# A change to a kernel

A Trainium2 kernel in raw Bass. Each change is traced through the code before it is run; then its result is given, and at the end why.

## The inputs

From the reference program:

~~~python
D_MODEL = 1024
BATCH = 1
SEQ = 256
DEPTH = 1
DEC_BATCH = 8
DEC_SEQ = 1
PAST_LEN = 2048
PAGE_SIZE = 128
HEAD_DIM = 64
ATTN_WIDTH = D_MODEL // 2
ATTN_HEADS = ATTN_WIDTH // HEAD_DIM
IDX_HEADS = 8
IDX_DIM = 64
TOPK_MAX = 256
Q_BLOCK = 128
POOL_WIDTH = D_MODEL - ATTN_WIDTH
POOL_WINDOWS = (2, 4, 8, 16)
POOL_GROUPS = len(POOL_WINDOWS)
POOL_CG = POOL_WIDTH // POOL_GROUPS
POOL_MAX = max(POOL_WINDOWS)
MIX_WIDTH = ATTN_WIDTH + POOL_WIDTH
IN_SPLITS = (ATTN_WIDTH, HEAD_DIM, HEAD_DIM, POOL_WIDTH, IDX_HEADS * IDX_DIM, IDX_DIM, IDX_HEADS)
IN_WIDTH = sum(IN_SPLITS)
N_MEM = 256
MEM_HEADS = 4
MEM_HEAD_DIM = D_MODEL // 8
N_EXPERTS = 32
TOP_K = 4
D_FF = D_MODEL
SWIGLU_LIMIT = 7.0
SWIGLU_ALPHA = 1.702
ROPE_THETA = 10000.0
EPS = 1e-6
NEG = -1e30
kernel_name = 'hymba_dsa_pool_moe_decode_step'
~~~

The reference program's inputs, by name, type and shape:

~~~text
x_prompt: float32 [1, 256, 1024]
x_sample: float32 [8, 1, 1024]
mem_prompt: float32 [1, 256, 1024]
cache_k: float32 [1, 160, 128, 64]
cache_v: float32 [1, 160, 128, 64]
cache_idx_k: float32 [1, 160, 128, 64]
state_pool: float32 [1, 8, 15, 512]
cache_mem_k: float32 [1, 8, 256, 4, 128]
cache_mem_v: float32 [1, 8, 256, 4, 128]
page_table: int32 [8, 16]
norm_mix: float32 [1, 1024]
w_in: float32 [1, 1024, 1736]
pool_w: float32 [1, 4, 128, 128]
pool_scale: float32 [1, 512]
w_o: float32 [1, 1024, 1024]
norm_mem: float32 [1, 1024]
w_mq: float32 [1, 1024, 4, 128]
w_mk: float32 [1, 1024, 4, 128]
w_mv: float32 [1, 1024, 4, 128]
w_mo: float32 [1, 4, 128, 1024]
norm_ffn: float32 [1, 1024]
router_w: float32 [1, 1024, 32]
router_b: float32 [1, 32]
w_up: float32 [1, 32, 1024, 2048]
b_up: float32 [1, 32, 2048]
w_down: float32 [1, 32, 1024, 1024]
b_down: float32 [1, 32, 1024]
norm_final: float32 [1024]
~~~

## The kernel

This version passes the check below. Parts that the changes do not touch are left out, as marked.

~~~python
from contextlib import ExitStack
import numpy as np
import concourse.bass as bass
from concourse import mybir
ALU = mybir.AluOpType
ACT = mybir.ActivationFunctionType
F32 = mybir.dt.float32
BF16 = mybir.dt.bfloat16
I32 = mybir.dt.int32
AX = mybir.AxisListType
P = 128
D = 1024
KD = D // P
TP = 256
# ... lines 15 to 17 left out
HD = 64
# ... lines 19 to 33 left out
NE = 32
# ... lines 35 to 43 left out
UNIT = 2048
BODY = 30
PARTS = 6
RING = 10
def shape_constants():
    c = {}
    p = np.arange(P)
    half = HD // 2
    inv = (10000.0 ** (-np.arange(half) / half)).astype(np.float32)
# ... lines 53 to 55 left out
    c["ident"] = np.eye(P)
    c["swap"] = np.eye(P)[p ^ half]
    c["cos"] = cos.T[p % half]
    c["sin"] = sin.T[p % half] * np.where(p % HD < half, -1.0, 1.0)[:, None]
# ... lines 60 to 113 left out
GROUPS = {
    "first": ["ident", "swap", "cos", "sin", "invcnt", "state_window", "block16", "steps", "head_of_row",
# ... lines 116 to 167 left out
def build(nc, ins, outs, consts, ybuf):
    (x_prompt, x_sample, mem_prompt, cache_k, cache_v, cache_idx_k, state_pool, cache_mem_k, cache_mem_v,
     page_table, norm_mix, w_in, pool_w, pool_scale, w_o, norm_mem, w_mq, w_mk, w_mv, w_mo, norm_ffn,
     router_w, router_b, w_up, b_up, w_down, b_down, norm_final) = ins
    (y_prompt, y_sample, new_k_p, new_v_p, new_idx_k_p, new_pool_p, new_mem_k_p, new_mem_v_p,
     new_k_s, new_v_s, new_idx_k_s, new_pool_s) = outs
    with ExitStack() as ctx:
        sems = {}
        def S(name):
            if name not in sems:
                sems[name] = ctx.enter_context(nc.semaphore(name))
            return sems[name]
# ... lines 180 to 215 left out
        ident = const("ident")
# ... lines 217 to 226 left out
        UT = misc(4, 16 + NT)
# ... lines 228 to 316 left out
        gate_b = at(temp_off, 512)
        sig_b = at(temp_off + 512, 512)
        act_b = stn
        actT = at(QB_off, 4, P)
# ... lines 321 to 352 left out
        def weights(use):
            return at(2 * (use % RING) * UNIT, 2 * UNIT)
# ... lines 355 to 358 left out
        outb_l = at(7 * UNIT, 512)
        psum = ctx.enter_context(nc.psum_tensor("psum", [P, 8 * 512], F32))
        banks = [psum[:, b * 512:(b + 1) * 512] for b in range(8)]
# ... lines 362 to 366 left out
        def take(pe, *job):
# ... lines 368 to 370 left out
            return banks[bank_of(n)]
# ... lines 372 to 375 left out
        def result(eng, *job):
            n = number[job]
            eng.wait_ge(S(f"filled{bank_of(n)}"), n // 8 + 1)
            return banks[bank_of(n)]
# ... lines 380 to 386 left out
        def by_sample(v, cols):
            return v[:, 0:288].rearrange("p (s x) -> p s x", s=2)[:, :, 0:128].rearrange(
                "p s (b j) -> p s b j", j=32)[:, :, :, cols]
        def spread_queries(eng, places):
            for src, off, col in ((qiT, home(12) + 3456, 8), (qT, QB_off, 0)):
                for o, lo in places:
                    eng.tensor_copy(by_sample(at(off, 288), slice(col + o, col + 8, 2))[lo:lo + 64],
                                    src[64 * o:64 * o + 64, :, TP:NT].rearrange("p h (s b) -> p s b h", s=2)
# ... lines 395 to 400 left out
        def store_keys(pool):
# ... lines 402 to 407 left out
            for t in range(2):
                rows = slice(t * P, (t + 1) * P)
# ... lines 410 to 431 left out
        def _(sp):
            def load(dst, src, name):
                sp.dma_start(dst, src).then_inc(S(name), 16)
# ... lines 435 to 452 left out
            for e in range(TS):
                sp.dma_start(ptab_v[e:P:TS, :], page_table.rearrange("b g -> g b"),
# ... lines 455 to 464 left out
            for o in range(2):
                wait_filled(sp, "sl", 3, o)
            load(w_mk_lo, w_mk_rows[:, 0:4, :], "w_mk_lo_in")
            load(w_mk_hi, w_mk_rows[:, 4:8, :], "w_mk_hi_in")
            for m in range(5, 9):
                wait_filled(sp, "z", m)
            load(w_mv_sb, w_mv[0].rearrange("(k p) h e -> p k (h e)", p=P), "w_mv_in")
            w_o_rows = w_o[0].rearrange("(k p) n -> p k n", p=P)
            wait_filled(sp, "mk", 1)
            load(w_o_sb[:, 6:8, :], w_o_rows[:, 6:8, :], "w_o_in")
            wait_filled(sp, "pw", 3)
            load(ybias[32:64, :], b_up[0, :, 0:D], "expert_bias_in")
            load(ybias[64:96, :], b_up[0, :, D:2 * D], "expert_bias_in")
            wait_filled(sp, "pv", 1)
            load(w_o_sb[:, 0:6, :], w_o_rows[:, 0:6, :], "w_o_in")
            wait_filled(sp, "spv")
            load(w_mq_sb, w_mq[0].rearrange("(k p) h e -> p k (h e)", p=P), "w_mq_in")
            load(at(group_at["late"], width["late"]), consts["late"], "late_tables_in")
            wait_filled(sp, "spo")
            load(km_raw, cache_mem_k[0].rearrange("b (t p) h e -> p b t (h e)", p=P), "km_in")
            load(w_mo_sb, w_mo[0].rearrange("h e n -> e h n"), "w_mo_in")
            wait_filled(sp, "wo", 7)
            load(vm, cache_mem_v[0].rearrange("b (t p) h e -> p b t (h e)", p=P), "vm_in")
            def load_half(use, e, half, name):
                o = use % PARTS - 4
                src = w_down[0, bass.ds(e, 1), o * 512:(o + 1) * 512, :].rearrange("o (p c) n -> p (o c) n", c=4)
                dst = weights(use).rearrange("p (c n) -> p c n", c=4)
                sp.dma_start(dst[:, 2 * half:2 * half + 2, :], src[:, 2 * half:2 * half + 2, :]).then_inc(S(name), 16)
# ... lines 493 to 499 stand in the diff
                else:
                    o = part - 4
                    src = w_down[0, bass.ds(e, 1), o * 512:(o + 1) * 512, :].rearrange("o (p c) n -> p (o c) n", c=4)
                    sp.dma_start(dst.rearrange("p (c n) -> p c n", c=4), src).then_inc(S(name), 16)
            def part_read(n, part):
                if part == 3:
                    sp.wait_ge(S("up_full"), n + 1)
                elif part == 5:
                    sp.wait_ge(S("down_full"), n + 1)
                else:
                    sp.wait_ge(S("part_read"), n * 4 + (part + 1 if part < 3 else 4))
            wait_filled(sp, "ckT", 15)
            for use in range(2):
                load_part(use, 0)
            wait_filled(sp, "sml")
            for use in range(2, 4):
                load_part(use, 0)
            wait_filled(sp, "smv", 1)
            for use in range(4, 6):
                load_part(use, 0)
            wait_filled(sp, "mpv", 3)
            sp.wait_ge(S("stored_small"), 16 * 11)
            load_part(6, 1)
            wait_filled(sp, "omt", 1)
            load_part(7, 1)
            wait_filled(sp, "mo", 7)
            load_part(8, 1)
            wait_filled(sp, "ss", 3)
            load_part(9, 1)
            sp.wait_ge(S("list_ready"), 3)
            loops = sp.value_load(n_loops[0:1, :], min_val=1, max_val=2)
            with sp.Fori(0, loops) as j:
                for use in range(BODY * PARTS):
                    n, later = use // PARTS, use + RING
                    if use == 0 or later % PARTS == 0:
                        e = sp.value_load(item_e[0:1, bass.ds(j * BODY + later // PARTS, 1)], min_val=0, max_val=NE - 1)
                    if use == 0:
                        sp.wait_ge(S("row_read"), j + 1)
                        load_half(later, e, 0, "slot0_in")
                        part_read(j * BODY, 0)
                        load_half(later, e, 1, "slot0_in")
                        continue
                    part_read(j * BODY + n, use % PARTS)
                    load_part(later, e)
            e = sp.value_load(item_e[0:1, bass.ds(loops * BODY + 1, 1)], min_val=0, max_val=NE - 1)
            sp.wait_ge(S("row_read"), loops + 1)
            load_half(RING, e, 0, "slot0_in")
            part_read(loops * BODY, 0)
            load_half(RING, e, 1, "slot0_in")
            part_read(loops * BODY, 1)
            load_half(RING + 1, e, 0, "slot1_in")
            load_half(RING + 1, e, 1, "last_half_in")
            part_read(loops * BODY, 2)
            load(gain_fin, norm_final.rearrange("(o d) -> o d", o=1).to_broadcast([P, D]), "gain_fin_in")
            for r in range(3):
                sp.wait_ge(S("y_ready"), r + 1)
                dst = y_prompt[0, r * P:(r + 1) * P, :] if r < 2 else y_sample.rearrange("b s d -> (b s) d")
                sp.dma_start(dst, ysb[0:ROWS[r], r, :]).then_inc(S("stored_y"), 16)
            sp.wait_ge(S("stored_y"), 48)
            sp.wait_ge(S("stored_state"), 16)
        @block.gpsimd
        def _(pool):
# ... lines 562 to 566 left out
            def gather(dst, cache, col, name):
                rows = cache[0].rearrange("n (q t) d -> (n q) (t d)", q=4)
                pool.indirect_dma_start(dst, None, rows, bass.IndirectOffsetOnAxis(ap=pidx[:, col:col + 1], axis=0)
# ... lines 570 to 573 left out
            def gather_values(n):
                rows = cache_v[0].rearrange("n (e t) d -> (n e) (t d)", e=8)
                pool.indirect_dma_start(V[:, n, :], None, rows, bass.IndirectOffsetOnAxis(ap=pidx_v[:, n:n + 1], axis=0)
# ... lines 577 to 593 left out
            for half in range(2):
                wait_filled(pool, "kt", 23 + 8 * half)
                for n in range(4 - 4 * half, 8 - 4 * half):
# ... lines 597 to 605 left out
            for g in range(4):
# ... lines 607 to 609 left out
                src = UT[:, g, 0:16 + TP]
                for n in range(g + 1):
                    d = 1 << n
                    lo = 2 * d - 1
                    dst = pool_a if n % 2 == 0 else pool_b
                    linked(pool.tensor_tensor(dst[:, lo:], src[:, lo:], src[:, lo - d:16 + TP - d], ALU.add))
                    src = dst
                pool.tensor_scalar(pooled[:, g, 16:TP], src[:, 32:16 + TP], 1.0 / POOL_W[g], None, ALU.mult)
                linked(pool.tensor_tensor(pooled[:, g, 0:16], src[:, 16:32], const("invcnt", 16)[:, g, :], ALU.mult))
# ... lines 619 to 638 left out
        def _(pe):
# ... lines 640 to 642 left out
            for n in range(9):
                pe.matmul(banks[bank_of(number["xT", KD - 1])][:, 0:P], ones, ones, start=True, stop=True)
            pe.wait_ge(S("ident_in"), 16)
            for t in range(3):
                pe.wait_ge(S(f"x_in{t}"), 16)
                r = ROWS[t]
                for k in range(KD):
                    b = banks[bank_of(number["xT", k])]
                    ins = pe.transpose(b[:, t * P:t * P + r], x_nat[0:r, t, k * P:(k + 1) * P], ident[0:r, 0:r])
                    if t == 2:
                        done(ins, "xT", k)
                if t == 0:
                    pe.wait_ge(S("gains_in"), 64)
                    b = banks[bank_of(number["xT", 0])]
                    pe.transpose(b[:, 384:412], gn[0:28, :], ident[0:28, 0:28])
# ... lines 658 to 714 left out
            def turn_keys(i):
                q = i // 8
                half = i // 4 % 2
                if i % 4 == 0:
                    pe.wait_ge(S(f"raw_{'ki'[half]}{q % 2}"), 16 * (q // 2 + 1))
                b = take(pe, "kt", i)
                for j in range(4):
                    pair = 4 * (i % 4) + j
                    ins = pe.transpose(b[:, j * P:(j + 1) * P],
                                       raw[q % 2][:, half, 2 * pair:2 * pair + 2, :].rearrange("p t d -> p (t d)"), ident)
                done(ins, "kt", i)
            def sample_logits(c):
# ... lines 727 to 729 left out
                for half, qq in enumerate((QB, QBI)):
                    for s in range(2):
                        for b4 in range(4):
                            n = 4 * s + b4
                            keys = KT[c % 2][:, half, n * NPG:(n + 1) * NPG, :].rearrange("p g t -> p (g t)")
                            for o in range(2):
                                rows = slice(64 * o, 64 * o + 64)
                                ins = pe.matmul(bs[o][32 * b4:32 * b4 + 32, 0:256], qq[rows, n, :],
                                                keys[rows, :], start=(half == s == 0), stop=(half == s == 1),
                                                skip_group_check=True)
                                if half == s == 1 and b4 == 3:
# ... lines 741 to 758 left out
            for t in range(3):
                ins = pe.transpose(b[0:ROWS[t], t * 72:(t + 1) * 72], kiT[0:72, t * P:t * P + ROWS[t]],
                                   ident[0:72, 0:72])
# ... lines 762 to 781 left out
            for t in range(3):
                ins = pe.transpose(b[0:ROWS[t], t * P:(t + 1) * P], kvT[:, t * P:t * P + ROWS[t]], ident)
# ... lines 784 to 814 left out
            def turn_memory(k):
                b = take(pe, "memT", k)
                pe.wait_ge(S("mem_in"), 16)
                for j in range(2):
                    for t in range(2):
                        ins = pe.transpose(b[:, j * 256 + t * P:j * 256 + (t + 1) * P],
                                           mem_nat[:, t, (k + j) * P:(k + j + 1) * P], ident)
# ... lines 822 to 838 left out
            def turn_probs(t, kt, g):
                b = take(pe, "pT", t, kt, g)
                pe.wait_ge(S("prob_p_ready"), t + 1)
                for i in range(4):
                    ins = pe.transpose(b[:, i * P:(i + 1) * P], prob[t][:, 4 * g + i, kt * P:(kt + 1) * P], ident)
                done(ins, "pT", t, kt, g)
            def memory_product(tag, t, w, lo=0, hi=KD):
                b = take(pe, tag, t) if lo == 0 else banks[bank_of(number[tag, t])]
# ... lines 847 to 862 left out
            for g in range(4):
                ins = pe.transpose(b[0:23, g * P:(g + 1) * P], UT[:, g, 16 + 241:16 + 264], ident)
# ... lines 865 to 906 left out
            for g in range(4):
                b = take(pe, "spT", g)
                pe.wait_ge(S("exp_s"), g + 1)
                for i in range(4):
                    ins = pe.transpose(b[:, i * P:(i + 1) * P], LGj[:, 4 * g + i], ident)
# ... lines 912 to 914 left out
            done(pe.transpose(b[0:1, 0:P], LG[:, PAST:NKEY], ident), "spn")
# ... lines 916 to 936 left out
            for g in range(2):
                b = take(pe, "mkT", g)
                for i in range(2):
                    for t in range(2):
                        h = 2 * g + i
                        ins = pe.transpose(b[:, i * NM + t * P:i * NM + (t + 1) * P],
                                           mknat[:, t, h * P:(h + 1) * P], ident)
# ... lines 944 to 946 left out
            for s in range(2):
                ins = pe.transpose(b[0:HD, s * P:(s + 1) * P], spo[:, s, :], ident)
# ... lines 949 to 961 left out
            def turn_cached(i):
                b = take(pe, "ckT", i)
                n = i // 2
                for j in range(2):
                    h = 2 * (i % 2) + j
                    for t in range(2):
                        ins = pe.transpose(b[:, j * NM + t * P:j * NM + (t + 1) * P],
                                           km_raw[:, n, t, h * P:(h + 1) * P], ident)
# ... lines 970 to 1009 left out
            for t in range(2):
                for m in range(2):
                    b = take(pe, "mpT", t, m)
                    pe.wait_ge(S("mprob_ready"), t + 3)
                    for h in range(MH):
                        ins = pe.transpose(b[:, h * P:(h + 1) * P], mprob[:, t, h * NM + m * P:h * NM + (m + 1) * P],
                                           ident)
# ... lines 1017 to 1019 left out
            for m in range(2):
                ins = pe.transpose(b[:, m * P:(m + 1) * P], smp[:, m * P:(m + 1) * P], ident)
# ... lines 1022 to 1044 left out
            for s in range(2):
                b = take(pe, "omt", s)
                wait_drained(pe, "smv", s)
                for h in range(MH):
                    ins = pe.transpose(b[:, h * P:(h + 1) * P], os_[:, s, h * P:(h + 1) * P], ident)
# ... lines 1050 to 1091 left out
            for g in range(2):
                pe.wait_ge(S("xn_ready"), 2 * KD + 4 * g + 4)
                for r in range(3):
                    b = take(pe, "xr", r, g)
                    for i in range(4):
                        k = 4 * g + i
                        ins = pe.transpose(b[0:ROWS[r], i * P:(i + 1) * P], h_gain[k][:, r * P:r * P + ROWS[r]], ident)
                    done(ins, "xr", r, g)
            psx, psx_t, psa_t, psh0, psh1, pso, psy0, psy1 = banks
            pss_t = psa_t
            held = bank_of(number[("pos",)])
            assert held in (5, 6, 7)
            gate_bank, item_bank = [banks[n] for n in (2, 5, 6, 7) if n != held][:2]
            def wait_last_drained(n):
                last = max(v for v in number.values() if bank_of(v) == n)
                pe.wait_ge(S(f"drained{n}"), last // 8 + 1)
# ... lines 1108 to 1112 left out
                                  start=(r == 0), stop=False, skip_group_check=True)
            def bias_rows():
                for o in range(2):
                    for g, ps in enumerate((psh0, psh1)):
                        rows = slice(32 + 32 * g, 64 + 32 * g)
                        pe.matmul(ps[64 * o:64 * o + 64, :], esel[rows, :], ybias[rows, o * 512:(o + 1) * 512],
                                  start=True, stop=False, skip_group_check=True)
            def gather_samples():
                for o in range(2):
                    ins = pe.matmul(psx[64 * o:64 * o + 64, :], slot_of[0:TS, 2, :],
                                    etab[0:TS, o * 512:(o + 1) * 512], start=False, stop=True, skip_group_check=True)
                ins.then_inc(S("xe_full"), 1)
            def turn_tokens(nth):
                pe.wait_ge(S("xe_copied"), nth)
                for c in range(4):
                    ins = pe.transpose(psx_t[:, c * P:(c + 1) * P], xe[:, c * P:(c + 1) * P], ident)
                ins.then_inc(S("xet_full"), 1)
            def turn_slots(src):
                for r in range(3):
# ... lines 1132 to 1139 stand in the diff
            def spread_rows(half):
                for i, ps in enumerate(spread_banks):
                    c = 4 * half + i
                    ins = pe.matmul(ps[:, 0:NT], outb[:, c * P:(c + 1) * P], ST[:, :], start=True, stop=True)
                    if i % 2 == 1:
                        ins.then_inc(S("y_full"), 1)
            def part_here(j, use):
                first = use % RING == 0
                extra = 16 if first and use >= RING else 0
                pe.wait_ge(S(f"slot{use % RING}_in"), j * (16 * BODY * PARTS // RING + (16 if first else 0))
                           + 16 * (use // RING + 1) + extra)
            def up_rows(w, g, k):
                lhs = xeT[:, k % 4, 64 * (k // 4):64 * (k // 4) + 64]
                ps = (psh0, psh1)[g]
                for o in range(2):
                    ins = pe.matmul(ps[64 * o:64 * o + 64, :], lhs,
                                    w[:, k % 2, g * 1024 + o * 512:g * 1024 + (o + 1) * 512],
                                    start=False, stop=(k == 7), skip_group_check=True)
                return ins
            def finished_rows(n, pair, half):
                if half == 0:
                    pe.wait_ge(S("rows_out"), n + 1)
                    pe.wait_ge(S("rows_out2"), n + 1)
                else:
                    pe.wait_ge(S("y_added"), pair * 4 + 2)
                spread_rows(half)
            def up_product(j, i, n, pair, spreads):
                pe.wait_ge(S("xet_copied"), n + 1)
                for part in range(3):
                    use = i * PARTS + part
                    part_here(j, use)
                    w = weights(use).rearrange("p (c n) -> p c n", c=2)
                    for k in (2 * part, 2 * part + 1):
                        for g in range(2):
                            ins = up_rows(w, g, k)
                        if i == 0 and k == 0:
                            ins.then_inc(S("row_read"), 1)
                        if k % 2:
                            ins.then_inc(S("part_read"), 1)
                            if spreads and part < 2:
# ... lines 1180 to 1185 stand in the diff
                        ins = up_rows(w, g, k)
                    ins.then_inc(S(name), 1)
            def down_rows(w, k):
                lhs = actT[:, k % 4, 64 * (k // 4):64 * (k // 4) + 64]
                for o in range(2):
                    ins = pe.matmul(pso[64 * o:64 * o + 64, :], lhs, w[:, k % 4, o * 512:(o + 1) * 512],
                                    start=(k == 0), stop=(k == 7), skip_group_check=True)
                return ins
            def down_part(j, i, half, ks):
                use = i * PARTS + 4 + half
                if ks[0] % 4 == 0:
                    part_here(j, use)
                w = weights(use).rearrange("p (c n) -> p c n", c=4)
                for k in ks:
                    ins = down_rows(w, k)
                if ks[-1] % 4 == 3:
                    ins.then_inc(S(("part_read", "down_full")[half]), 1)
            def expert(j, i, n, pair, early=False):
# ... lines 1204 to 1206 left out
                gather_prompts(n + 2)
                pe.wait_ge(S("gate_ready"), n + 1)
                pe.wait_ge(S("up_clipped"), n + 1)
                bias_rows()
                gather_samples()
                pe.wait_ge(S("act_ready"), n + 1)
                pe.wait_ge(S("st_copied"), pair + 1)
                turn_activations()
                turn_tokens(n + 2)
                pe.wait_ge(S("actt_copied"), n + 1)
                down_part(j, i, 0, (0, 1, 2, 3))
                if i % 2 == 1:
                    pe.wait_ge(S("gated_ready"), n + 1)
                    turn_slots(gated)
                elif not early:
                    pe.wait_ge(S("xet_copied"), n + 2)
                    finished_rows(n, pair, 0)
                down_part(j, i, 1, (4, 5, 6, 7))
                if i % 2 == 0 and not early:
                    finished_rows(n, pair, 1)
            tiles = [(psum[:, 0:1024], 0), (psum[:, 6 * 512:8 * 512], 1), (psum[:, 3 * 512:5 * 512], 2)]
            def turn_residual(r):
                w, ps = ROWS[r], tiles[r][0]
                for k in range(KD):
                    pe.matmul(ps[0:w, k * P:(k + 1) * P], hT[:, k, r * P:r * P + w], ident, is_transpose=True,
                              start=(k % 4 == 0), stop=False, skip_group_check=True)
            def spread_before_last(r):
                w, ps = ROWS[r], tiles[r][0]
                for o in range(2):
                    rows = slice(64 * o, 64 * o + 64)
                    pe.matmul(ps[0:w, o * 512:(o + 1) * 512], ST[rows, r * P:r * P + w], outb[rows, 0:512],
                              start=False, stop=False, skip_group_check=True)
            def last_expert(j, n, pair):
                pe.wait_ge(S("xet_copied"), n + 1)
                for part in range(4):
# ... lines 1242 to 1249 stand in the diff
                    ins.then_inc(S("part_read" if part < 3 else "up_full"), 1)
                    if part == 0:
                        pe.wait_ge(S("gated_ready"), n + 1)
                        turn_slots(gated)
                        pe.wait_ge(S("y_added"), pair * 4 + 4)
                        turn_residual(0)
                    elif part == 1:
                        turn_residual(1)
                        pe.wait_ge(S("st_copied"), pair + 2)
                        turn_slots(gated_l)
                pe.wait_ge(S("rows_out"), n + 1)
# ... lines 1261 to 1271 stand in the diff
            pe.wait_ge(S("expert_bias_in"), 32)
            pe.wait_ge(S("first_esel"), 1)
            wait_last_drained(3)
            wait_last_drained(4)
            bias_rows()
            b = take(pe, "pos")
            pe.wait_ge(S("masks_ready"), 1)
            pe.matmul(b[:, 0:96], const("before"), maskr.rearrange("p r e -> p (r e)"), start=True, stop=False,
                      skip_group_check=True)
            for r in range(3):
                pe.matmul(b[:, 96:128], ones, maskr[:, r, :], start=False, stop=(r == 2), skip_group_check=True)
            pe.matmul(b[:, 32:96].rearrange("p (a e) -> p a e", a=2), ones,
                      maskr[:, 0:1, :].to_broadcast([P, 2, NE]), start=False, stop=False, skip_group_check=True)
            done(pe.matmul(b[:, 64:96], ones, maskr[:, 1, :], start=False, stop=True, skip_group_check=True), "pos")
            for n in range(8):
                if n not in (3, 4, held):
                    wait_last_drained(n)
            gather_prompts(1)
            gather_samples()
            pe.wait_ge(S("list_ready"), 1)
            loops = pe.value_load(n_loops[0:1, :], min_val=1, max_val=2)
            pe.wait_ge(S("gates_ready"), 1)
            for r in range(3):
                ins = pe.transpose(gate_bank[0:NE, r * P:r * P + ROWS[r]], meta[0:ROWS[r], r, 1, :],
                                   ident[0:ROWS[r], 0:ROWS[r]])
            ins.then_inc(S("gates_turned"), 1)
            turn_tokens(1)
            pe.wait_ge(S("items_found"), 2)
            pe.matmul(item_bank[:, 0:LIST], ones, diag_e, start=True, stop=True)
            pe.matmul(item_bank[:, 128:128 + LIST], ones, diag[:, 0:LIST], start=True, stop=True
                      ).then_inc(S("items_spread"), 1)
            pe.wait_ge(S("down_bias_in"), 16)
            wait_drained(pe, "pos")
            with pe.Fori(0, loops) as j:
                for i in range(BODY):
                    expert(j, i, j * BODY + i, j * (BODY // 2) + i // 2)
# ... lines 1308 to 1313 stand in the diff
                if r == 2:
                    spread_before_last(2)
                for o in range(2):
                    ins = pe.matmul(ps[0:w, o * 512:(o + 1) * 512], ST_l[64 * o:64 * o + 64, r * P:r * P + w],
                                    outb_l[64 * o:64 * o + 64, :], start=False, stop=True, skip_group_check=True)
                ins.then_inc(S("y_sum"), 1)
        @block.scalar
        def _(act):
            def copy(out, in_, *job):
                ins = act.activation(out, in_, ACT.Copy)
                if job:
                    ins.then_inc(drained(*job), 1)
                return ins
            def squares(n, tag):
                act.activation(stat[:, 60:61], stat[:, 61:62], ACT.Sqrt)
                for m in range(KD):
                    wait_drained(act, tag, m)
                    act.activation(xnT[:, m, :], hT[:, m, :], ACT.Square).then_inc(S("squares"), 1)
                    if n == 3:
                        act.activation(h_gain[m], hT[:, m, :], ACT.Copy, scale=gains[:, 16 + m:17 + m]
# ... lines 1334 to 1349 left out
            for k in range(KD):
                b = result(act, "xT", k)
                act.activation(xnT[:, k, :], b[:, 0:NT], ACT.Copy, scale=gains[:, k:k + 1]).then_inc(S("xn_ready"), 1)
            def keep_z(m):
# ... lines 1354 to 1356 left out
                elif m == 4:
                    copy(kvT, b[:, 0:NT], "z", m)
                elif m in ROPED:
# ... lines 1360 to 1441 left out
            def scale_probs(t):
                act.wait_ge(S("sums_inverted"), t + 1)
                for h in range(NH):
                    ins = act.activation(prob[t][:, h, :], prob[t][:, h, :], ACT.Copy,
# ... lines 1446 to 1466 left out
            for g in range(4):
                b = result(act, "pw", g)
                act.activation(mixT[:, 4 + g, :], b[:, 0:NT], ACT.Copy, scale=gains[:, 24 + g:25 + g]
# ... lines 1470 to 1491 left out
            act.activation(spo, b[:, 0:2 * HD].rearrange("p (s d) -> p s d", s=2), ACT.Copy, scale=stat[:, 2:3]
# ... lines 1493 to 1552 left out
            for r, g in ((2, 0), (0, 1), (0, 0), (2, 1), (1, 0), (1, 1)):
# ... lines 1554 to 1558 left out
                act.activation(out.rearrange("p (c q) -> p c q", c=4), b[0:w, :].rearrange("p (q c) -> p c q", c=4),
                               ACT.Copy, scale=rstd_t[0:w, r:r + 1]).then_inc(drained("xr", r, g), 1)
            def copy_tokens(nth):
                act.wait_ge(S("xe_full"), nth)
                act.activation(xe, banks[0][:, :], ACT.Copy).then_inc(S("xe_copied"), 1)
            def copy_turned(nth):
                act.wait_ge(S("xet_full"), nth)
                act.activation(xeT.rearrange("p c q -> p (c q)"), banks[1][:, :], ACT.Copy).then_inc(S("xet_copied"), 1)
            act.wait_ge(S("top_ready"), 1)
            for r in range(3):
                w = ROWS[r]
                act.activation(expr[0:w, r, :], lgr[0:w, r, :], ACT.Exp, bias=stat[0:w, r:r + 1]).then_inc(S("exp_r"), 1)
            copy_tokens(1)
            copy_turned(1)
            act.wait_ge(S("gates_turned"), 1)
            act.wait_ge(S("zeroed"), 7)
            gate_bank = [banks[n] for n in (2, 5, 6, 7) if n != bank_of(number[("pos",)])][0]
            act.activation(ST[0:NE, :], gate_bank[0:NE, 0:NT], ACT.Copy).then_inc(S("st_copied"), 1)
            act.wait_ge(S("list_ready"), 3)
            loops = act.value_load(n_loops[0:1, :], min_val=1, max_val=2)
            def turn_out(dst, n):
                act.wait_ge(S("st_full"), n + 1)
                act.activation(dst, banks[2][:, 0:NT], ACT.Copy).then_inc(S("st_copied"), 1)
            def expert(b, n, pair, last, own_rows=True):
                if last:
                    turn_out(ST, pair)
                    turn_out(ST_l, pair + 1)
                act.wait_ge(S("gate_ready"), n + 1)
# ... lines 1587 to 1594 stand in the diff
                    turn_out(ST, pair)
                if own_rows:
                    act.wait_ge(S("down_full"), n + 1)
                    if b == 0:
                        act.wait_ge(S("y_full"), pair * 4 + 4)
                    act.activation(outb[64 * b:64 * b + 64, 512:1024], banks[5][64:128, :], ACT.Copy
                                   ).then_inc(S("rows_out2"), 1)
            with act.Fori(0, loops) as j:
                for i in range(BODY):
                    expert(i % 2, j * BODY + i, j * (BODY // 2) + i // 2, False)
# ... lines 1605 to 1610 stand in the diff
                act.wait_ge(S("y_sum"), r + 1)
                act.activation(ysb[0:w, r, :], psum[0:w, lo * 512:lo * 512 + D], ACT.Square,
                               accum_out=stat[0:w, 48 + r:49 + r]).then_inc(S("ysq"), 1)
                act.wait_ge(S("ysq"), r + 1)
                act.activation(stat[0:w, 54 + r:55 + r], stat[0:w, 48 + r:49 + r], ACT.Sqrt, bias=stat[0:w, 61:62],
                               scale=1.0 / D).then_inc(S("ystd"), 1)
        @block.vector
        def _(dve):
            steps = [0]
            def step():
                steps[0] += 1
                return 1
            def link(ins):
                steps[0] += 1
                ins.then_inc(S("dve_step"), 1)
                dve.wait_ge(S("dve_step"), steps[0])
            def scale_tokens(gain, factor):
                for k in range(KD):
                    ins = dve.scalar_tensor_tensor(out=xnT[:, k, :], in0=hT[:, k, :], scalar=gains[:, gain + k:gain + k + 1],
# ... lines 1630 to 1662 left out
            for r in range(3):
                dve.tensor_scalar(xdiag[:, r, :], ident, stat[:, 56 + r:57 + r], None, ALU.mult
# ... lines 1665 to 1677 left out
            def rotate(m):
# ... lines 1679 to 1685 left out
                if m in (4, 13):
                    own, rest = (kvT, slice(64, P)) if m == 4 else (kiT, slice(64, 72))
# ... lines 1688 to 1743 left out
            for t in range(2):
# ... lines 1745 to 1747 left out
                for n in range(TOPK_P // 8):
                    src = a if n == 0 else x
                    link(dve.max(top8, src))
                    if n < TOPK_P // 8 - 1:
                        link(dve.match_replace(x, top8, src, -FMAX))
# ... lines 1753 to 1790 left out
            def beside_round(r):
                if r in (0, 1):
                    take_logits(1, r)
                elif r == 2:
                    max_logits(1, 0, 4)
                    invert_sums(0)
                elif r == 3:
                    max_logits(1, 1, 4).then_inc(S("max_p"), 1)
                elif r == 5:
                    invert_sums(1)
                elif r == 6:
# ... lines 1802 to 1812 left out
            need, below, upper, part, offset, row_cnt = (small[:, n:n + 1] for n in (8, 9, 10, 11, 12, 13))
# ... lines 1814 to 1820 left out
            dve.tensor_scalar(part, b[:, 0:1], -8.5, sign, ALU.add, ALU.mult).then_inc(drained("cnt", 0), 1)
# ... lines 1822 to 1825 left out
            link(dve.tensor_scalar(bits, part, -0.5, float(1 << ROUNDS[0]), ALU.add, ALU.mult))
# ... lines 1827 to 1844 left out
            dve.tensor_scalar(part, below, 2.0, -1.0, ALU.mult, ALU.add).then_inc(S("dve_step"), step())
            link(dve.tensor_scalar(need, below, -float(NKEY), float(TOPK_S), ALU.mult, ALU.add))
            b = result(dve, "ge")
            dve.tensor_scalar(offset, b[:, 0:1], part, need, ALU.mult, ALU.add).then_inc(drained("ge"), 1)
# ... lines 1849 to 1876 left out
            for o in range(2):
                ins = dve.tensor_copy(mixT[64 * o:64 * o + 64, 0:4, TP:NT].rearrange("p h (s b) -> p h s b", s=2),
                                      by_sample(b, slice(o, 8, 2))[0:HD].rearrange("p s b h -> p h s b"))
# ... lines 1880 to 2012 left out
            last = overc[:, nj * NE - 1:nj * NE]
            link(dve.tensor_scalar(stat[:, 43:44], last, 1.0, 1.0, ALU.is_ge, ALU.add))
# ... lines 2015 to 2020 left out
            dve.tensor_scalar(stat[:, 42:43], last, const("item_no"), None, ALU.is_lt).then_inc(S("item_e"), 1)
# ... lines 2022 to 2024 left out
            dve.tensor_scalar(diag_e, ident[:, 0:LIST], stat[:, 40:41], None, ALU.mult).then_inc(S("items_found"), 1)
            dve.tensor_scalar(diag, ident, stat[:, 41:42], None, ALU.mult).then_inc(S("items_found"), 1)
            dve.wait_ge(S("items_spread"), 1)
            b = [banks[n] for n in (2, 5, 6, 7) if n != bank_of(number[("pos",)])][1]
# ... lines 2029 to 2033 left out
            def link_ge(name, ins, value):
                ins.then_inc(S(name), 1)
                dve.wait_ge(S(name), value)
            def take_item(nth, e):
                link_ge("cur_step", dve.tensor_copy(cur, meta[:, :, :, bass.ds(e, 1)].rearrange("p r g o -> p r (g o)")),
                        nth * 2 - 1)
                link_ge("cur_step", dve.tensor_scalar(posb, cur[:, :, 0], base[:, bass.ds(nth - 1, 1)], None,
                                                      ALU.subtract), nth * 2)
            def assign_slots(nth, e):
                dve.tensor_scalar(esel, const("part32", SLOTS), item_x[:, bass.ds(nth - 1, 1)], None, ALU.is_equal)
# ... lines 2044 to 2048 left out
            def gate_slots(dst, half):
                for r in range(3):
                    ins = dve.tensor_scalar(dst[:, r, half * SLOTS:(half + 1) * SLOTS], const("iota64"), posb[:, r:r + 1],
# ... lines 2052 to 2059 left out
            def activate(n):
                dve.wait_ge(S("gate_full"), n + 1)
                dve.tensor_scalar(gate_b, banks[3], 7.0, None, ALU.min).then_inc(S("gate_ready"), 1)
                dve.wait_ge(S("gate_ready"), n + 1)
                dve.wait_ge(S("sig_ready"), n + 1)
                dve.tensor_tensor(gate_b, gate_b, sig_b, ALU.mult).then_inc(S("gated_act"), 1)
                dve.wait_ge(S("up_full"), n + 1)
                link_ge("up_clipped", dve.tensor_scalar(act_b, banks[4], 7.0, -7.0, ALU.min, ALU.max), n + 1)
                dve.wait_ge(S("gated_act"), n + 1)
                turned = "p (q c) -> p c q"
                dve.scalar_tensor_tensor(out=sig_b.rearrange("p (c q) -> p c q", c=4), in0=act_b.rearrange(turned, c=4),
                                         scalar=1.0, in1=gate_b.rearrange(turned, c=4), op0=ALU.add, op1=ALU.mult
                                         ).then_inc(S("act_ready"), 1)
            def expert(b, n, pair):
                e = dve.value_load(item_e[0:1, bass.ds(n + 2, 1)], min_val=0, max_val=NE - 1)
                activate(n)
# ... lines 2076 to 2085 left out
                dve.wait_ge(S("down_full"), n + 1)
                dve.tensor_copy(outb[64 * b:64 * b + 64, 0:512], banks[5][0:64, :]).then_inc(S("rows_out"), 1)
# ... lines 2088 to 2091 left out
            take_item(1, 0)
            gate_slots(gated, 0).then_inc(S("gated_ready"), 1)
            dve.wait_ge(S("xe_full"), 1)
            dve.wait_ge(S("gated_ready"), 1)
            assign_slots(2, 1)
            dve.wait_ge(S("down_bias_in"), 16)
            dve.sem_inc(S("rows_out"), 1)
            dve.sem_inc(S("rows_out2"), 1)
            loops = dve.value_load(n_loops[0:1, :], min_val=1, max_val=2)
            with dve.Fori(0, loops) as j:
                for i in range(BODY):
                    expert(i % 2, j * BODY + i, j * (BODY // 2) + i // 2)
            for m in range(4):
                add_rows(loops * (BODY // 2), m)
            activate(loops * BODY)
            dve.wait_ge(S("xe_full"), loops * BODY + 2)
            dve.tensor_copy(gated[:, :, SLOTS:2 * SLOTS], gated[:, :, 0:SLOTS])
            for half in range(2):
                ins = gate_slots(gated_l, half)
# ... lines 2111 to 2119 stand in the diff
                dve.wait_ge(S("ystd"), r + 1)
                link(dve.reciprocal(stat[0:w, 57 + r:58 + r], stat[0:w, 54 + r:55 + r]))
                dve.scalar_tensor_tensor(out=ysb[0:w, r, :], in0=psum[0:w, lo * 512:lo * 512 + D],
                                         scalar=stat[0:w, 57 + r:58 + r], in1=gain_fin[0:w, :], op0=ALU.mult,
                                         op1=ALU.mult).then_inc(S("y_ready"), 1)
_INS = ["x_prompt", "x_sample", "mem_prompt", "cache_k", "cache_v", "cache_idx_k", "state_pool", "cache_mem_k",
        "cache_mem_v", "page_table", "norm_mix", "w_in", "pool_w", "pool_scale", "w_o", "norm_mem", "w_mq", "w_mk",
        "w_mv", "w_mo", "norm_ffn", "router_w", "router_b", "w_up", "b_up", "w_down", "b_down", "norm_final"]
_OUTS = [(1, TP, D), (TS, 1, D), (1, 1, TP, HD), (1, 1, TP, HD), (1, 1, TP, HD), (1, 1, 15, 512),
         (1, 1, NM, MH, P), (1, 1, NM, MH, P), (1, TS, 1, HD), (1, TS, 1, HD), (1, TS, 1, HD), (1, TS, 15, 512)]
def kernel(**inputs):
    import concourse.bacc as _bacc
    from concourse.bass_utils import run_bass_kernel_spmd as _run
    nc = _bacc.Bacc("TRN2", target_bir_lowering=False, num_devices=1)
    arrays, ins, outs, consts = {}, [], [], {}
    for name in _INS:
        a = np.ascontiguousarray(inputs[name])
        arrays[f"in_{name}_dram"] = a
        ins.append(nc.dram_tensor(f"in_{name}_dram", a.shape, mybir.dt.from_np(a.dtype), kind="ExternalInput").ap())
# ... lines 2139 to 2149 left out
~~~

## The check

Each version is built for the chip and then run in the instruction-level simulator with its race detector on. The run must end, and the outputs must be finite and agree with the reference within bounds. A version can fail by a data race, a semaphore race, a deadlock, NaN or inf, wrong values, a read of memory that it has not written, or a refusal by the build. The simulator fills memory that was never written with NaN and refuses most reads of bytes that still belong to an earlier tile.

## Change 1, to the kernel above

~~~diff
--- before.py
+++ after.py
@@ -493,7 +493,12 @@
             def load_part(use, e):
                 part = use % PARTS
                 dst, name = weights(use), f"slot{use % RING}_in"
-                if part < 4:
+                if use % (BODY * PARTS) == PARTS + 3:
+                    src = w_up[0, bass.ds(e, 1), 512:1024, :].rearrange("o (p c) n -> p (o c) n", c=4)
+                    dst = dst.rearrange("p (c n) -> p c n", c=2)
+                    sp.dma_start(dst[:, 0:1, :], src[:, 2:3, :]).then_inc(S(name), 16)
+                    sp.dma_start(dst[:, 1:2, :], src[:, 3:4, :]).then_inc(S("up_end_in"), 16)
+                elif part < 4:
                     o, c = part // 2, 2 * (part % 2)
                     src = w_up[0, bass.ds(e, 1), o * 512:(o + 1) * 512, :].rearrange("o (p c) n -> p (o c) n", c=4)
                     sp.dma_start(dst.rearrange("p (c n) -> p c n", c=2), src[:, c:c + 2, :]).then_inc(S(name), 16)
@@ -1132,8 +1137,8 @@
                     w = ROWS[r]
                     ins = pe.transpose(psa_t[:, r * P:r * P + w], src[0:w, r, :], ident[0:w, 0:w])
                 ins.then_inc(S("st_full"), 1)
-            def turn_activations():
-                for c in range(4):
+            def turn_activations(cs=range(4)):
+                for c in cs:
                     ins = pe.transpose(psa_t[:, c * P:(c + 1) * P], sig_b[:, c * P:(c + 1) * P], ident)
                 ins.then_inc(S("actt_full"), 1)
             spread_banks = (psy0, psy1, psx, psx_t)
@@ -1180,6 +1185,8 @@
                                 finished_rows(n, pair, part)
                 use = i * PARTS + 3
                 part_here(j, use)
+                if i == 1:
+                    pe.wait_ge(S("up_end_in"), 16 * j + 16)
                 w = weights(use).rearrange("p (c n) -> p c n", c=2)
                 for g, name in enumerate(("gate_full", "up_full")):
                     for k in (6, 7):
@@ -1242,8 +1249,9 @@
                     use = PARTS + part
                     part_here(j, use)
                     w = weights(use).rearrange("p (c n) -> p c n", c=2)
-                    for g, k in ([(0, 6), (0, 7), (1, 6), (1, 7)] if part == 3 else
-                                 [(g, k) for k in (2 * part, 2 * part + 1) for g in range(2)]):
+                    for k, g in ((2 * part, 0), (2 * part, 1), (2 * part + 1, 0), (2 * part + 1, 1)):
+                        if (k, g) == (7, 0):
+                            pe.wait_ge(S("up_end_in"), 16 * j + 16)
                         ins = up_rows(w, g, k)
                         if (g, k) == (0, 7):
                             ins.then_inc(S("gate_full"), 1)
@@ -1261,11 +1269,14 @@
                 for r in range(2):
                     spread_before_last(r)
                 pe.wait_ge(S("st_copied"), pair + 3)
-                pe.wait_ge(S("act_ready"), n + 1)
-                turn_activations()
+                for half in range(2):
+                    pe.wait_ge(S("act_ready"), n + 1 + half)
+                    turn_activations((2 * half, 2 * half + 1))
                 turn_residual(2)
                 pe.wait_ge(S("actt_copied"), n + 1)
-                down_part(j, 1, 0, (0, 1, 2, 3))
+                down_part(j, 1, 0, (0, 1))
+                pe.wait_ge(S("actt_copied"), n + 2)
+                down_part(j, 1, 0, (2, 3))
                 down_part(j, 1, 1, (4, 5))
                 pe.wait_ge(S("last_half_in"), 16)
                 down_part(j, 1, 1, (6, 7))
@@ -1308,6 +1319,7 @@
             expert(loops, 0, loops * BODY, loops * (BODY // 2), early=True)
             last_expert(loops, loops * BODY + 1, loops * (BODY // 2))
             pe.wait_ge(S("rows_out"), loops * BODY + 3)
+            pe.wait_ge(S("rows_out2"), loops * BODY + 2)
             pe.wait_ge(S("st_copied"), loops * (BODY // 2) + 3)
             for ps, r in tiles:
                 w = ROWS[r]
@@ -1587,8 +1599,11 @@
                 act.activation(sig_b, gate_b, ACT.Sigmoid, scale=1.702).then_inc(S("sig_ready"), 1)
                 if not last:
                     copy_tokens(n + 2)
-                act.wait_ge(S("actt_full"), n + 1)
-                act.activation(actT.rearrange("p c q -> p (c q)"), banks[2], ACT.Copy).then_inc(S("actt_copied"), 1)
+                for half in range(2 if last else 1):
+                    cols = slice(256 * half, 256 * half + 256) if last else slice(0, 512)
+                    act.wait_ge(S("actt_full"), n + 1 + half)
+                    act.activation(actT.rearrange("p c q -> p (c q)")[:, cols], banks[2][:, cols], ACT.Copy
+                                   ).then_inc(S("actt_copied"), 1)
                 if not last:
                     copy_turned(n + 2)
                 if b == 1 and not last:
@@ -1605,6 +1620,8 @@
             expert(0, loops * BODY, loops * (BODY // 2), False, own_rows=False)
             expert(1, loops * BODY + 1, loops * (BODY // 2), True, own_rows=False)
             act.activation(stat[:, 60:61], stat[:, 40:41], ACT.Sqrt)
+            act.wait_ge(S("down_full"), loops * BODY + 2)
+            act.activation(outb_l[:, 256:512], banks[5][:, 256:512], ACT.Copy).then_inc(S("rows_out2"), 1)
             act.wait_ge(S("eps_set"), 1)
             for r, lo in enumerate((0, 6, 3)):
                 w = ROWS[r]
@@ -2111,9 +2128,24 @@
             ins.then_inc(S("gated_ready"), 1)
             dve.wait_ge(S("down_full"), loops * BODY + 1)
             dve.tensor_copy(outb[:, 0:512], banks[5]).then_inc(S("rows_out"), 1)
-            activate(loops * BODY + 1)
+            n = loops * BODY + 1
+            dve.wait_ge(S("gate_full"), n + 1)
+            dve.tensor_scalar(gate_b, banks[3], 7.0, None, ALU.min).then_inc(S("gate_ready"), 1)
+            dve.wait_ge(S("up_full"), n + 1)
+            link_ge("up_clipped", dve.tensor_scalar(act_b, banks[4], 7.0, -7.0, ALU.min, ALU.max), n + 1)
+            dve.wait_ge(S("gate_ready"), n + 1)
+            dve.wait_ge(S("sig_ready"), n + 1)
+            dve.tensor_tensor(gate_b, gate_b, sig_b, ALU.mult).then_inc(S("gated_act"), 1)
+            dve.wait_ge(S("gated_act"), n + 1)
+            turned = "p (q c) -> p c q"
+            for half in range(2):
+                cs = slice(2 * half, 2 * half + 2)
+                dve.scalar_tensor_tensor(out=sig_b.rearrange("p (c q) -> p c q", c=4)[:, cs],
+                                         in0=act_b.rearrange(turned, c=4)[:, cs], scalar=1.0,
+                                         in1=gate_b.rearrange(turned, c=4)[:, cs], op0=ALU.add, op1=ALU.mult
+                                         ).then_inc(S("act_ready"), 1)
             dve.wait_ge(S("down_full"), loops * BODY + 2)
-            dve.tensor_copy(outb_l, banks[5]).then_inc(S("rows_out"), 1)
+            dve.tensor_copy(outb_l[:, 0:256], banks[5][:, 0:256]).then_inc(S("rows_out"), 1)
             dve.wait_ge(S("gain_fin_in"), 16)
             for r, lo in enumerate((0, 6, 3)):
                 w = ROWS[r]
~~~

### Trace

1. Hunks in order.
 - `load_part`: uses with `use % 180 == 9` split into two DMAs into slot 9, the second on new semaphore `up_end_in`.
 - `turn_activations(cs)`: takes a chunk list; writes `psa_t` (bank 2), increments `actt_full`.
 - `up_product`: extra wait on `up_end_in` at i == 1.
 - `last_expert` up part: order k then g, wait on `up_end_in` before (7, 0).
 - `last_expert` down part: two halves, with waits on `act_ready` n+1 and n+2 and on `actt_copied` n+1 and n+2.
 - PE tail: wait on `rows_out2`.
 - ACT `expert`: last case copies bank 2 to `actT` in two column halves.
 - ACT tail: copies bank 5 columns 256:512 to `outb_l`, increments `rows_out2`.
 - DVE tail: `activate` written out with two `act_ready` increments; bank 5 columns 0:256 copied to `outb_l`.

2. Which uses take the new load? The prefetch calls `load_part(9, 1)`: 9 % 180 = 9. In the loop, `later = use + RING` runs from 11 to 189 through `load_part` (use 0 goes through `load_half`). Only 189 satisfies it, at use 179. 189 % 6 = 3 and 189 % 10 = 9, so part 3 and slot 9 as before. The old source for part 3 was o = 1, c = 2, rows 512:1024, chunks `2:4`; the new pair is `2:3` and `3:4`. The same bytes reach the same halves.

3. Do the `up_end_in` counts match? Increments total 16 for the prefetch plus 16 per loop trip. Trip j = 0 waits for 16 at i = 1; with loops = 2, trip 1 waits for 32; the tail waits for 16*loops + 16. Could a later DMA fill an earlier wait? The load for 189 is issued after `sp.wait_ge(S("down_full"), n + 1)` for expert 29 of that trip, long after PE passed its wait at i = 1. No two increments are in flight together. `slot9_in` keeps 16 per use, so `part_here` is unchanged.

4. Is slot 9's second half read only after landing? In `up_product` both waits come ahead of part 3. In the tail, k = 6 reads `w[:, 0]`, covered by `slot9_in`; k = 7 reads `w[:, 1]`, and the `up_end_in` wait precedes (7, 0). Both hold. The new loop order for part 3 is (6,0), (6,1), (7,0), (7,1). `gate_full` is raised at g = 0, k = 7, the last write to bank 3; the following (7,1) writes bank 4. `up_full` follows on that. DVE reading bank 3 beside PE writing bank 4 is different banks. Parts 0 to 2 keep their old order.

5. DVE tail: with n = loops*BODY + 1, bank 3 is clipped into `gate_b`, bank 4 into `act_b`. `link_ge("up_clipped", …)` orders `act_b` before its reader. `gate_ready` and `sig_ready` precede the product; `gated_act` precedes the halves. Each half writes `sig_b` columns 256*half on, chunks 2*half and 2*half+1. PE transposes read just those columns after `act_ready` n+1 and n+2. SBUF here is disjoint: DVE's second half writes columns 256:512 while PE reads 0:256. It closes.

6. Now bank 2 in the tail. PE executes `turn_activations((0, 1))`, writing bank 2 columns 0:256 and raising `actt_full` to n+1. ACT is released by `act.wait_ge(S("actt_full"), n + 1 + half)` with half = 0 and reads `banks[2][:, 0:256]` on all 128 partitions. PE meanwhile needs only `pe.wait_ge(S("act_ready"), n + 1 + half)` with half = 1, raised by DVE's second `scalar_tensor_tensor`, which waits on neither PE nor ACT. Then PE writes bank 2 columns 256:512, all quadrants.

7. Does anything order that PE write after the ACT read? PE's first wait on `actt_copied` n+1 stands after the loop and after `turn_residual(2)`. `st_copied` was waited for earlier and concerns the ST copies. So no: ACT's first-half read and PE's second transposes are unordered. The columns are disjoint, but the Trainium skill's PSUM page says a TensorE write and a ScalarE read in one bank and quadrant at once raise `PSUM_COLLISION`, even at disjoint columns, and that guarding must be by bank and quadrant. This is a bank conflict.

8. Is it likely to overlap in time? DVE's second half op follows the first immediately, while PE turns two 128-column chunks and ACT starts its copy. ACT's read and PE's next transposes fall in about the same interval. Ordering is missing whatever the timing.

9. Bank 5 at the end. PE raises `down_full` after (6, 7). DVE then runs `tensor_copy(outb_l[:, 0:256], banks[5][:, 0:256])`, and ACT, on the same count `loops * BODY + 2`, runs the copy of `banks[5][:, 256:512]`. Both engines read all 128 partitions of bank 5, released by the same increment, and no wait lies between the two. The same page counts reads against reads as collisions too. The ordinary rows in the printed code split by partition instead: DVE takes `banks[5][0:64, :]` and ACT `banks[5][64:128, :]`, different quadrants. The new split by columns loses that separation. A second conflict, nearly simultaneous by construction.

10. Remaining counts. `rows_out2`: 1 from `sem_inc`, loops*BODY in the loop, none in the tail experts (`own_rows=False`), plus the new one: loops*BODY + 2, equal to the new PE wait. `rows_out`: 1 + loops*BODY + 1 + 1, matching +3. `actt_copied` ends at n+2, as PE waits. Before ACT's half 1, `actt_full` n+2 is raised by PE without needing ACT, so no cycle forms.

11. `actT` reads: `down_part(…, (0, 1))` uses chunks 0 and 1 after n+1; (2, 3) follow n+2; (4, 5) and (6, 7) have both halves. `part_here` triggers at ks[0] = 0 and 4; for (2, 3) and (6, 7) it is skipped, already satisfied or covered by `last_half_in`. `part_read` at ks ending in 3 still fires once. `turn_residual(2)` writes banks 3 and 4 after `act_ready` n+2, hence after both clips. All close. Values would be right if nothing collided.

12. Weighing: weights, counts and values hold; no deadlock appears. Two pairs of accesses to one PSUM bank by different engines lack ordering: PE write against ACT read in bank 2, met first, then DVE read against ACT read in bank 5. The forecast is a failure by a data race in the form of a PSUM bank conflict. The remaining doubt is whether the detector judges by bank or only by overlapping bytes.

Verdict before the run: it fails with a data race (chance of passing: 10 in 100).

### Result

The version failed with a data race.

~~~text
PsumBankConflict: PSUM bank conflict (core 0): Activation READ(psum) and the earlier PE WRITE(psum) both use PSUM bank 2, partitions 0-31, and nothing orders them: the earlier instruction is PE instruction #3323 and engine Activation is only synchronized with PE instructions through #3321.
Prior Instruction I-7011 :  PE Matmult out=[dt.float32@psum_set+1408:[[4096, 128], [1, 128]]] in=[dt.float32@mem_set+41096:[[53208, 128], [1, 128]], dt.float32@mem_set+48537:[[53208, 128], [1, 128]]] start_tensor_calc=True stop_tensor_calc=True is_transpose=True tile_size=(128, 128) tile_position=(0, 0)  update:S[actt_full]++1
Current Instruction I-8043 : ACT Activation wait:S[actt_full]>=R[Activation_tmp_8022] out=[dt.float32@mem_set+49369:[[53208, 128], [1, 256]]] in=[dt.float32@psum_set+1024:[[4096, 128], [1, 256]], 0, 1, 0] func=ActivationFunctionType.Copy  update:S[actt_copied]++1
~~~

## Trying a fix

Step 7 found this fault. PE #3323 writes at psum_set+1408, chunk 3 of bank 2; the ACT read at +1024 is synchronized only through #3321, the end of the first half. The second half must wait for `actt_copied`. Step 9's bank 5 pair is split by partition.

~~~diff
--- before.py
+++ after.py
@@ -1272,4 +1272,6 @@
                 for half in range(2):
                     pe.wait_ge(S("act_ready"), n + 1 + half)
+                    if half == 1:
+                        pe.wait_ge(S("actt_copied"), n + 1)
                     turn_activations((2 * half, 2 * half + 1))
                 turn_residual(2)
@@ -1622,5 +1624,5 @@
             act.activation(stat[:, 60:61], stat[:, 40:41], ACT.Sqrt)
             act.wait_ge(S("down_full"), loops * BODY + 2)
-            act.activation(outb_l[:, 256:512], banks[5][:, 256:512], ACT.Copy).then_inc(S("rows_out2"), 1)
+            act.activation(outb_l[64:128, :], banks[5][64:128, :], ACT.Copy).then_inc(S("rows_out2"), 1)
             act.wait_ge(S("eps_set"), 1)
             for r, lo in enumerate((0, 6, 3)):
@@ -2146,5 +2148,5 @@
                                          ).then_inc(S("act_ready"), 1)
             dve.wait_ge(S("down_full"), loops * BODY + 2)
-            dve.tensor_copy(outb_l[:, 0:256], banks[5][:, 0:256]).then_inc(S("rows_out"), 1)
+            dve.tensor_copy(outb_l[0:64, :], banks[5][0:64, :]).then_inc(S("rows_out"), 1)
             dve.wait_ge(S("gain_fin_in"), 16)
             for r, lo in enumerate((0, 6, 3)):
~~~

ACT raises `actt_copied` to n + 1 after reading the first half, without needing the second transposes, so the new wait orders bank 2 and closes no cycle. Bank 5 is then read by DVE and ACT in different quadrants, and the two copies still fill `outb_l` before the PE's waits on both counts. No count changes. A hazard in left-out lines or one hidden by the first stop is the remaining risk, and it looks small. Chance of passing: 88 in 100.

The patched version passed the check.

The pass confirms bank 2 as ordered: ACT's first read precedes PE's second write. The patch cures the fault, though it was not run on a chip. It gives up the overlap of the second transposes with ACT's first copy, and the column split of `outb_l`, but keeps ACT's share. The bank 5 hunks were not tested alone. The later wait on `actt_copied` at n + 1 is now redundant.

## Why change 1 failed

The rule is that engines are kept apart by PSUM bank and quadrant, not by columns; it stands on the Trainium skill's PSUM page. The earlier kernel turned all four chunks before its single increment, so ACT read after the last write. A chip could be harmed too: that page measured collisions at disjoint columns, with error 1004 and wrong reads when the accesses overlap. This kernel was not run there.

The trace in hindsight. The forecast before the run was right. Steps 6 and 7 decided it, and both hold. The counts of step 10 stand: `rows_out2` reaches loops*BODY + 2, `rows_out` loops*BODY + 3 and `actt_copied` n + 2. Step 8 was a guess about timing and carried no weight. The result settles step 12's doubt: the checker judges by bank and partitions, since the columns are disjoint. Step 9's second fault in bank 5 was not reached by the failing run. The patched version does not have it, because DVE and ACT now read different quadrants.

To carry over. When a transpose-and-copy through one PSUM bank is split into column halves to overlap engines, check that the second half's write waits for the first half's read, or goes to another bank or to other quadrants. Disjoint columns give no protection. The same holds for reads of one bank and quadrant by two engines.
